# A change to a kernel

A Trainium2 kernel in Tile. Each change is traced through the code before it is run; then its result is given, and at the end why.

## The inputs

From the reference program:

~~~python
D_MODEL = 2048
BATCH = 1
SEQ = 256
DEPTH = 1
D_MIX = D_MODEL
SSD_WIDTH = D_MIX // 2
ATT_WIDTH = D_MIX - SSD_WIDTH
SSD_HEAD_DIM = 64
SSD_HEADS = SSD_WIDTH // SSD_HEAD_DIM
SSD_GROUPS = 2
SSD_STATE = 128
SSD_CHUNK = 128
CONV_WIDTH = 4
CONV_CH = SSD_WIDTH + 2 * SSD_GROUPS * SSD_STATE
ATT_HEAD_DIM = 64
ATT_HEADS = ATT_WIDTH // ATT_HEAD_DIM
ATT_KV_HEADS = 4
ATT_GROUP = ATT_HEADS // ATT_KV_HEADS
KV_WIDTH = ATT_KV_HEADS * ATT_HEAD_DIM
CMP_BLOCK = 32
CMP_STRIDE = 16
CMP_HIDDEN = 256
SEL_BLOCK = 64
N_SELECT = 16
WINDOW = 512
Q_BLOCK = 128
N_BRANCH = 3
ROPE_THETA = 500000.0
ROPE_DIM = ATT_HEAD_DIM // 4
D_FF = -((-8 * D_MODEL) // (3 * 256)) * 256
NORM_EPS = 1e-6
NEG_INF = -1e30
FORCE_SCORE = 1e4
IN_WIDTHS = (SSD_WIDTH, CONV_CH, SSD_HEADS, ATT_WIDTH, KV_WIDTH, KV_WIDTH, KV_WIDTH, KV_WIDTH, KV_WIDTH, KV_WIDTH, ATT_HEADS * N_BRANCH)
D_IN = sum(IN_WIDTHS)
D_MIX_2 = D_MODEL
D_FOX = D_MIX_2 // 2
D_HGRN = D_MIX_2 - D_FOX
FOX_HEADS = 8
def setup_inputs(seed=0):
    out = dict(first_inputs(seed))
    for name, value in second_inputs(seed + 1).items():
        if name != "x":
            out[name + "_2"] = value
    return out
def setup_inputs(seed=0):
    import zlib
    import numpy as np
    out = dict(_drawn_inputs(seed))
    spreads = {}
    factors = {'conv_b': 2.723,
     'cmp_pe_k': 8.0,
     'g_mix_pre_2': 2.698,
     'g_hgrn_out_2': 34.892,
     'g_mix_post_2': 32.732,
     'g_ffn_pre_2': 41.439,
     'conv_b_2': 40.329,
     'g_ffn_post_2': 187.303,
     'g_ple_in_2': 189.705,
     'g_ple_post_2': 200.0}
    for name, (base, spread) in spreads.items():
        noise = np.random.default_rng([zlib.crc32(name.encode()), seed]).standard_normal(out[name].shape)
        drawn = base * np.exp(spread * noise) if base else spread * noise
        out[name] = jnp.asarray(drawn.astype(out[name].dtype))
    for name, factor in factors.items():
        out[name] = (out[name] * factor).astype(out[name].dtype)
    return out
~~~

## The kernel

This version passes the check below. Parts that the changes do not touch are left out, as marked.

~~~python
from contextlib import ExitStack
import numpy as np
import concourse.bass as bass
import concourse.tile as tile
from concourse import mybir
F32 = mybir.dt.float32
F32R = mybir.dt.float32r
U32 = mybir.dt.uint32
AF = mybir.ActivationFunctionType
OP = mybir.AluOpType
AX = mybir.AxisListType
T = 256
D = 2048
KD = D // 128
FF = 5632
NF = FF // 128
EPS = 1e-6
NEG = -1e30
HEADS = 16
# ... lines 20 to 27 stand in the diff
def _columns(table, spec):
    at = 0
    for name, n in spec:
        table[name] = (at, at + n)
        at += n
    return at
N_PAR = _columns(PAR, [
# ... lines 35 to 41 stand in the diff
    ("ident", 128), ("tri", 128), ("ones", 128), ("after", 128), ("cos", 16), ("sin", 16),
    ("causal", 256), ("cmp_bias", 30), ("cmp_keep", 30), ("diag8", 8), ("hg", 768),
])
def constants():
    c = np.zeros((128, N_CST), np.float32)
    def put(name, a):
        lo, hi = CST[name]
        c[:len(a), lo:hi] = np.asarray(a, np.float32).reshape(len(a), hi - lo)
    i = np.arange(128)
# ... lines 51 to 71 left out
    put("hg", hg)
    return c
class Net:
    def __init__(self, ctx, tc, a, out):
        self.tc, self.nc, self.a, self.out = tc, tc.nc, a, out
        self.fix = ctx.enter_context(tc.tile_pool(name="fix", bufs=1))
# ... lines 78 to 86 stand in the diff
        return (eng or self.nc.vector).tensor_tensor(out, x, y, op=op)
    def stt(self, out, x, s, y, op0, op1, **kw):
        return self.nc.vector.scalar_tensor_tensor(out, x, s, y, op0=op0, op1=op1, **kw)
    def ts(self, out, x, s1, s2, op0, op1=None, eng=None):
        kw = {} if op1 is None else {"op1": op1}
        return (eng or self.nc.vector).tensor_scalar(out, x, s1, s2, op0=op0, **kw)
    def mm(self, out, l, r, start=True, stop=True):
        return self.nc.tensor.matmul(out, l, r, start=start, stop=stop, skip_group_check=True)
    def slot(self, shape, name, dt=F32, tag="keep"):
        return self.big.tile(shape, dt, name=name, tag=tag, bufs=SLOTS[tag][0])
    def small(self, shape, name):
        return self.wk.tile(shape, F32, name=name, tag="m1", bufs=6)
    def bank(self, shape, name="m", tag="a"):
        return self.mp.tile(shape, F32, name=name, tag=tag, bufs=BANKS[tag])
    def reserve(self, t):
# ... lines 102 to 108 stand in the diff
    def cst(self, name, rows=128):
        lo, hi = CST[name]
        return self.cst_t[:rows, lo:hi]
    def operand(self, n, name, tag="keep"):
        per = SLOTS[tag][1] // 2
        tiles = [self.slot([128, per, 2, T], f"{name}{i}", F32R, tag) for i in range(-(-n // per))]
        return [tiles[k // per][:, k % per] for k in range(n)]
    def hidden(self, name):
        return self.operand(28, name) + self.operand(16, name + "w", "work")
    def split(self, xs, k, x, gain=None):
        t = xs[k]
        if gain is None:
            self.act(t[:, 0], x)
            self.tt(t[:, 1], x, t[:, 0].bitcast(F32), OP.subtract)
        else:
            self.act(t[:, 0], x, scale=gain)
            self.stt(t[:, 1], x, gain, t[:, 0].bitcast(F32), OP.mult, OP.subtract)
    def weights(self, src, n):
        nc = self.nc
        raw = self.ring.tile([128, RING], F32, name="raw", tag="raw", bufs=4)
        hi = self.ring.tile([128, RING], F32R, name="hi", tag="hi")
        lo = self.ring.tile([128, RING], F32R, name="lo", tag="lo")
# ... lines 131 to 137 left out
    def lin_b(self, src, ft, ks, xs, step):
        ps = self.st.tile([128, 2, T], F32, name="psb", tag="st")
        k0, last = ks[0], ks[-1]
        for at in range(k0, last + 1, step):
            n = min(step, last + 1 - at)
            with self.urgent():
                hi, lo = self.weights(src[ft, :, at:at + n, :], n * 128)
# ... lines 145 to 150 left out
    def lead_b(self, src, n, xs, feed=None):
        ps = [self.st.tile([128, 2, T], F32, name=f"psl{f}", tag="st") for f in range(n)]
        for at in range(0, KD, 2):
            if feed:
                feed(at)
            with self.urgent():
                hi, lo = self.weights(src[:n, :, at:at + 2, :].rearrange("f p k c -> p f (k c)"), n * 256)
# ... lines 158 to 164 left out
    def joined(self, ps):
        c = self.wk.tile([128, T], F32, name="jc", tag="jc")
        self.act(c, ps[:, 1])
        m = self.wk.tile([128, T], F32, name="jm", tag="jm")
        self.tt(m, ps[:, 0], c, OP.add)
        return m
    def lin_a(self, src, c, w, xs, step, ps=None):
        if ps is None:
            ps = [self.st.tile([128, 512], F32, name=f"psa{i}", tag="st") for i in range(2)]
        for at in range(0, len(xs), step):
# ... lines 175 to 185 stand in the diff
                    self.mm(p, xh, l, start=False, stop=False)
                    self.mm(p, xl, h, start=False, stop=k == len(xs) - 1)
        return ps
    def scaled(self, out, ps, r):
        self.turn ^= 1
        if self.turn:
            self.act(out, ps, scale=r)
        else:
            self.ts(out, ps, r, None, OP.mult)
    def chunk(self, src, c, w, xs, step, r, dst):
        ps = self.lin_a(src, c, w, xs, step)
        lo, hi = c * w, (c + 1) * w
        with self.urgent():
            for b, e, t, at in dst:
                x, y = max(lo, b), min(hi, e)
                if x < y:
                    for i in range(2):
                        self.scaled(t[:, i, at + x - b:at + y - b], ps[i][:, x - lo:y - lo], r[:, i:i + 1])
    def sum_squares(self, acc, k, x, scale=1.0):
        if k == 0:
            self.act(acc, x, AF.Square, scale=scale)
        else:
            sq = self.wk.tile([128, T], F32, name="sq", tag="sq", bufs=2)
            self.act(sq, x, AF.Square, scale=scale)
# ... lines 210 to 216 stand in the diff
        if n > 16:
            self.act(r, m, AF.Ln)
            self.act(r, r, AF.Exp, scale=-0.5)
        else:
            self.tt(r, m, self.mhalf[:, :n], OP.pow, self.nc.gpsimd)
        self.tt(q, r, r, OP.mult)
        self.stt(q, q, -0.5, m, OP.mult, OP.mult)
        self.stt(r, q, 1.5, r, OP.add, OP.mult)
        return r
    def across(self, acc, name, tag):
        p = self.bank([128, T], name, tag) if tag else self.st.tile([128, T], F32, name=name, tag="st")
        self.mm(p, self.cst("ones"), acc)
# ... lines 229 to 236 stand in the diff
            self.mm(p[:, i:i + 1], rb[:1, i * 128:(i + 1) * 128], self.cst("ones", 1)[:, :1])
        r = self.fix.tile([128, 2], F32, name=name, tag="rcol", bufs=2)
        self.nc.vector.tensor_copy(r, p)
        return r
    def flip(self, out, x):
        self.nc.tensor.transpose(out, x, self.cst("ident")[:x.shape[0], :x.shape[0]])
    def moved(self, out, ps):
        self.turn ^= 1
        if self.turn:
            self.act(out, ps)
        else:
            self.nc.vector.tensor_copy(out, ps)
    def load(self):
        nc = self.nc
        self.par_t = self.fix.tile([128, N_PAR], F32, name="par")
        self.cst_t = self.fix.tile([128, N_CST], F32, name="cst")
        self.h = self.fix.tile([128, KD, T], F32, name="h")
        self.mhalf = self.fix.tile([128, 16], F32, name="mhalf")
        nc.vector.memset(self.mhalf, -0.5)
        with self.urgent():
            nc.sync.dma_start(self.par_t[:, :16], self.a["par"][:, :16])
    def first_operand(self):
        self.acc = self.fix.tile([128, T], F32, name="acc0", tag="acc", bufs=2)
        self.xs = self.operand(KD, "xs", "operand")
        def feed(k):
            nc = self.nc
# ... lines 263 to 270 stand in the diff
        return feed
    def feature_tile(self, out, src, ft, xs, rb):
        ps = self.lin_b(src, ft, range(KD), xs, 8)
        with self.urgent():
            self.tt(out, self.joined(ps), rb, OP.mult)
    def cmp_columns(self):
        self.kc = self.slot([128, 4, T], "kc")
        for ft in range(4):
            self.feature_tile(self.kc[:, ft], self.a["w_cmp"], ft, self.xs, self.rb)
# ... lines 280 to 291 stand in the diff
        nc, a = self.nc, self.a
        g = []
        for v in range(2):
            pe = self.par("pe_v" if v else "pe_k").rearrange("p (a k) -> p a k", a=2)
            g0 = self.slot([128, 2, 2, 16, 16], f"g0{v}", tag="work")
# ... lines 297 to 311 left out
        for at in range(0, 16, 4):
# ... lines 313 to 335 left out
    def cmp_tables(self):
        nc = self.nc
        hid, w2 = self.compressed()
        p = self.bank([128, 4, 16], "kcmp")
        for k in range(2):
            self.mm(p.rearrange("p g i -> p (g i)"), w2[:, 0, k].rearrange("p a d -> p (a d)"), hid[:, k, :64],
                    start=k == 0, stop=k == 1)
        self.kb = self.fix.tile([128, 4, 2, 15], F32, name="kb")
        nc.gpsimd.memset(self.kb, 0.0)
        for s in range(2):
            nc.vector.tensor_copy(self.kb[s * 64:(s + 1) * 64, :, s], p[s * 64:(s + 1) * 64, :, :N_CMP])
        self.vb = []
        hv = hid[:, :, 64:].rearrange("p k (g i) -> p k g i", g=4)
        for half in range(2):
            p = self.bank([120, 64], "vcmp")
            hh = self.small([128, 2, 2, 4, 15], "hh")
            for k in range(2):
                nc.vector.tensor_copy(hh[:, k], hv[:, k, 2 * half:2 * half + 2, None, :N_CMP].to_broadcast([128, 2, 4, 15]))
            for k in range(2):
                self.mm(p, hh[:, k].rearrange("p g j i -> p (g j i)"), w2[:, 1, k, 0], start=k == 0, stop=k == 1)
            v = self.small([120, 64], "vc")
            nc.vector.tensor_copy(v, p)
            vb = self.misc[:120, 512 * half:512 * half + 512].rearrange("p (h d) -> p h d", h=8)
            self.tt(vb, v[:, None, :].to_broadcast([120, 8, 64]),
                    self.cst("diag8", 120)[:, :, None].to_broadcast([120, 8, 64]), OP.mult)
            self.vb.append(vb)
# ... lines 362 to 368 left out
    def rope(self, dst, src, n, tag):
        c = self.cst("cos").rearrange("p (a d) -> p a d", a=2)[:, :, None, :].to_broadcast([128, 2, n, 8])
        s = self.cst("sin").rearrange("p (a d) -> p a d", a=2)[:, :, None, :].to_broadcast([128, 2, n, 8])
        t = [self.small([128, 2, 16, 8], f"rp{i}")[:, :, :n] for i in range(4)]
        x1, x2 = src[:, :, :, 0:8], src[:, :, :, 8:16]
        self.tt(t[0], x1, c, OP.mult)
        self.tt(t[1], x2, s, OP.mult)
        self.tt(t[2], x2, c, OP.mult)
        self.tt(t[3], x1, s, OP.mult)
        for d in dst:
            self.tt(d[:, :, :, 0:8], t[0], t[1], OP.subtract)
            self.tt(d[:, :, :, 8:16], t[2], t[3], OP.add)
    def flipped_pairs(self, src, name):
        out = self.slot([128, 8, T], name)
        for j in range(0, 8, 2):
            p = self.bank([128, 2, 2, 128], "fl", "b")
            for q in range(2):
                for i in range(2):
# ... lines 387 to 408 stand in the diff
        for i in range(2):
            p = self.bank([128, 16, 15], "cs")
            for j in range(8):
                self.mm(p[:, 2 * j:2 * j + 2], qu[:, j, i * 128:(i + 1) * 128], self.kb[:, j // 2])
            s = self.small([128, 16, 15], "cmps")
            mx = self.small([128, 16], "cmpm")
            bias = self.cst("cmp_bias").rearrange("p (a i) -> p a i", a=2)[:, i, None, :].to_broadcast([128, 16, 15])
            keep = self.cst("cmp_keep").rearrange("p (a i) -> p a i", a=2)[:, i, None, :].to_broadcast([128, 16, 15])
            self.tt(s, p, bias, OP.add)
            nc.vector.tensor_reduce(mx, s, axis=AX.X, op=OP.max)
            self.tt(s, s, mx[:, :, None].to_broadcast([128, 16, 15]), OP.subtract)
            self.act(s, s, AF.Exp, scale=0.125)
            nc.vector.tensor_reduce(mx, s, axis=AX.X, op=OP.add)
            nc.vector.reciprocal(mx, mx)
            self.tt(mx, mx, self.gate[:, i, :, 0], OP.mult)
            self.tt(s, s, keep, OP.mult)
            self.tt(s, s, mx[:, :, None].to_broadcast([128, 16, 15]), OP.mult)
            pt = self.bank([120, 2, 128], "cpt", "b")
            for half in range(2):
                self.flip(pt[:, half], s[:, 8 * half:8 * half + 8].rearrange("p h i -> p (h i)"))
            t = self.misc[:120, 1024 + 256 * i:1280 + 256 * i].rearrange("p (a t) -> p a t", a=2)
            self.moved(t, pt)
            self.pc.append(t)
# ... lines 432 to 435 left out
    def nsa_group(self, g, i, ma):
# ... lines 437 to 442 left out
        for q in range(2):
            scores = self.slot([128, 2, 2, T], "ns", tag="work")
            st = self.small([128, 2, 2, 2], "nst")
            for j in range(2):
# ... lines 447 to 450 left out
                for r in range(2):
                    x, lo, s = scores[:, j, r, :n], st[:, 0, j, r:r + 1], st[:, 1, j, r:r + 1]
# ... lines 453 to 479 left out
    def to_operand(self, xs, k0, src, gain=None):
        for j in range(0, 8, 2):
            p = self.bank([128, 2, 2, 128], "fl", "b")
            for q in range(2):
                for i in range(2):
                    self.flip(p[:, q, i], src[:, i, (j + q) * 128:(j + q + 1) * 128])
            for q in range(2):
                x = p[:, q].rearrange("p a b -> p (a b)")
                self.split(xs, k0 + j + q, x, None if gain is None else gain[:, j + q:j + q + 1])
    def ssd_columns(self):
        a = self.a
        cw = self.par("conv_w").rearrange("p (f j) -> p f j", j=4)
        cb = self.par("conv_b")
        self.xc = self.slot([128, 8, T], "xc")
        self.bc = self.slot([128, 4, T], "bc", tag="work")
        feed = self.first_operand()
        lead = self.lead_b(a["w_xbc"], 3, self.xs, feed)
        for ft in range(12):
            u = self.wk.tile([128, T], F32, name="cu", tag="cv", bufs=3)
            if ft < 3:
                with self.urgent():
                    m = self.joined(lead[ft])
                    if ft == 0:
                        self.rb = self.norm(self.acc, "n0", "c")
                        self.r = self.columns(self.rb, "r0", "c")
                    self.tt(u, m, self.rb, OP.mult)
            else:
                self.feature_tile(u, a["w_xbc"], ft, self.xs, self.rb)
            y = self.xc[:, ft] if ft < 8 else self.bc[:, ft - 8]
            with self.urgent():
                self.act(y, u, AF.Identity, scale=cw[:, ft, 3:4], bias=cb[:, ft:ft + 1])
                for s in range(1, 4):
                    self.stt(y[:, s:], u[:, :T - s], cw[:, ft, 3 - s:4 - s], y[:, s:], OP.mult, OP.add)
            if ft % 4 == 3:
# ... lines 514 to 523 stand in the diff
        def row(name):
            return self.par(name)[:, None, :].to_broadcast(n)
        x, e, q, s2 = (self.small(n, f"dt_{s}") for s in "xeqs")
        self.dt = self.fix.tile(n, F32, name="dt")
        self.tt(x, self.ug[:, :, 48:64], row("dt_bias"), OP.add)
        self.stt(e, x, -1.0, x, OP.mult, OP.min)
        self.act(e, e, AF.Exp)
        self.ts(q, e, 2.0, None, OP.add)
# ... lines 532 to 539 left out
        self.stt(self.dt, q, 2.0, x, OP.mult, OP.add)
        al = self.fix.tile([128, 16], F32, name="al")
        self.act(al, self.par("a_log"), AF.Exp)
        self.adt = self.fix.tile(n, F32, name="adt")
        self.stt(self.adt, self.dt, -1.0, al[:, None, :].to_broadcast(n), OP.mult, OP.mult)
        p = self.bank([128, 3, 16], "ac")
        for c in range(2):
            self.mm(p[:, c], self.cst("tri"), self.adt[:, c])
# ... lines 548 to 556 stand in the diff
            for f in range(0, 8, 4):
# ... lines 558 to 564 stand in the diff
        for g in range(2):
            self.flip(p[:, g], self.bc[:, g, :128])
        self.misc2 = self.slot([128, 2048], "misc2")
        bt = self.misc2[:, 512:768].rearrange("p (g s) -> p g s", g=2)
# ... lines 569 to 575 stand in the diff
            self.mm(p, bt[:, g], xd[:, 8 * g:8 * g + 8].rearrange("p h d -> p (h d)"))
            self.moved(st[:, g], p)
        self.state = st
        p = self.bank([128, 2, 2, 128], "cb")
        for g in range(2):
            for c in range(2):
                s = slice(c * 128, (c + 1) * 128)
                self.mm(p[:, g, c], self.bc[:, g, s], self.bc[:, 2 + g, s])
        self.cbm = self.misc2[:, :512].rearrange("p (g s) -> p g s", g=4)
# ... lines 585 to 630 stand in the diff
        self.tt(h, h, ps[:, 1], OP.add)
    def ffn_hidden(self, gate, up):
        self.act(gate, gate, AF.Silu)
        v = self.wk.tile([128, T], F32, name="hv", tag="hv")
        self.tt(v, gate, up, OP.mult)
        return v
    def block1(self):
        a = self.a
        self.load()
        self.ssd_columns()
        self.att_columns([0])
        self.ssd_steps()
        self.ssd_tokens()
# ... lines 644 to 665 stand in the diff
            with self.urgent():
                self.add_to_h(ft, ps)
# ... lines 668 to 673 stand in the diff
                if ft == 0:
                    rb = self.norm(acc, "n1", "c")
                g = self.joined(pg)
                self.tt(g, g, rb, OP.mult)
                self.act(g, g, AF.Silu)
            pu = self.lin_b(a["w_up"], ft, range(KD), xs, 8)
            with self.urgent():
                u = self.joined(pu)
# ... lines 682 to 685 left out
    def between(self, hs):
# ... lines 687 to 689 left out
        acc = self.fix.tile([128, T], F32, name="acc2", tag="acc", bufs=2)
        acc_w = self.fix.tile([128, T], F32, name="acc3", tag="acc", bufs=2)
        self.xs = self.operand(KD, "x2", "operand")
        for ft in range(KD):
# ... lines 694 to 722 left out
    def hgrn_head(self, h, f, q):
# ... lines 724 to 730 left out
        self.act(t, t, AF.Ln, bias=1.0)
# ... lines 732 to 769 left out
        st = w[:, :2].rearrange("p a b -> p (a b)")[:, :384].rearrange("p (c t) -> p c t", c=3)
# ... lines 771 to 814 left out
    def fox(self, ms):
# ... lines 816 to 824 left out
        self.act(t, t, AF.Ln, bias=1.0)
        self.stt(uf, uf, 0.0, t, OP.min, OP.subtract)
        scale = 128.0 ** -0.5
        self.ts(uf, uf, -(128.0 ** 0.5), None, OP.mult)
        lo, hi = CST["tri"][0], CST["ones"][1]
        tri2, tri = self.cst_t[:, lo:hi], self.cst("tri")
        mask = self.cst("causal")
        for h in range(8):
# ... lines 833 to 844 left out
            st = self.small([128, 2, 2], "fst")
            for c, (b, e, m) in enumerate(((0, 128, mask[:, 128:]), (128, 384, mask))):
                nc.vector.tensor_tensor_reduce(p[:, b:e], ps[:, b:e], m, op0=OP.add, op1=OP.min, scale=-scale,
                                               scalar=3e38, accum_out=st[:, 0, c:c + 1])
                self.act(p[:, b:e], p[:, b:e], AF.Exp, scale=-1.0, bias=st[:, 0, c:c + 1],
                         accum_out=st[:, 1, c:c + 1])
# ... lines 851 to 853 left out
            pt = self.bank([128, 3, 128], "fpt", "b")
            for c in range(3):
                self.flip(pt[:, c], p[:, 128 * c:128 * c + 128])
            t = w[:, :384]
            self.moved(t, pt.rearrange("p a b -> p (a b)"))
            o = self.bank([128, T], "fo", "c")
            v = self.fv[:, :, 128 * h:128 * h + 128]
            self.mm(o, v[:, 0], t[:, :256], stop=False)
            self.mm(o[:, 128:], v[:, 1], t[:, 256:], start=False)
            self.split(ms, h, o)
    def add_normed(self, y, acc, name, xs, gain, acc2):
        rb = self.norm(acc, name)
        for k in range(KD):
            t = self.wk.tile([128, T], F32, name="jm", tag="jm")
            h = self.h[:, k]
            self.tt(t, y[k], rb, OP.mult)
            self.tt(h, h, t, OP.add)
            self.split(xs, k, h, gain[:, k:k + 1])
            self.sum_squares(acc2, k, h)
    def wide(self, name, tag="keep"):
        t = [self.slot([128, 8, T], f"{name}{i}", tag=tag) for i in range(2)]
        return [x[:, k] for x in t for k in range(8)]
    def column(self, name):
        return self.fix.tile([128, T], F32, name=name, tag="acc", bufs=2)
    def project(self, pr, c, tags):
        ps = [self.bank([128, 512], f"pj{c}{i}", t) for i, t in enumerate(tags)]
        return self.lin_a(self.a["w_proj"], c, 512, pr, 2, ps)
    def mixed(self):
        a = self.a
        self.hgrn()
        ms = self.operand(8, "mf")
# ... lines 885 to 889 left out
        ms = ms + self.operand(8, "mh")
        self.to_operand(ms, 8, self.ob)
        for ft in range(KD):
# ... lines 893 to 896 left out
        acc = self.column("acc4")
        for ft in range(KD):
# ... lines 899 to 905 left out
    def ffn2(self, mix, acc):
        a = self.a
        xs, acc2 = self.operand(KD, "xg", "operand"), self.column("acc5")
        with self.urgent():
            self.add_normed(mix, acc, "n4", xs, self.par("ffn_pre"), acc2)
        cw = self.par("conv_w2").rearrange("p (f j) -> p f j", j=3)
        cb = self.par("conv_b2")
        hs = self.hidden("hg")
        rb, gate = None, None
        lead = self.lead_b(a["w_up2"], 3, xs)
        for n in range(2 * NF):
            ft = n // 2 + NF * (n % 2)
            ps = lead[n] if n < len(lead) else self.lin_b(a["w_up2"], n, range(KD), xs, 8)
            with self.urgent():
                if rb is None:
                    rb = self.norm(acc2, "n5")
                u = self.joined(ps)
                self.tt(u, u, rb, OP.mult)
                y = self.wk.tile([128, T], F32, name="cv", tag="cv", bufs=3)
                self.act(y, u, AF.Identity, scale=cw[:, ft, 2:3], bias=cb[:, ft:ft + 1])
                for s in (1, 2):
                    self.stt(y[:, s:], u[:, :T - s], cw[:, ft, 2 - s:3 - s], y[:, s:], OP.mult, OP.add)
                if n % 2 == 0:
                    self.act(y, y, AF.Silu)
# ... lines 930 to 934 left out
        acc = self.column("acc6")
        for ft in range(KD):
# ... lines 937 to 943 left out
    def block2(self):
        a, nc = self.a, self.nc
        mix, acc = self.mixed()
# ... lines 947 to 952 left out
        ff, acc = self.ffn2(mix, acc)
# ... lines 954 to 963 left out
        xs, acc2 = self.operand(KD, "xp"), self.column("acc7")
        with self.urgent():
            self.add_normed(ff, acc, "n6", xs, self.par("ple_in"), acc2)
        rows = self.slot([128, 2048], "rows")
        nc.scalar.dma_start(rows, a["row"])
        ss = self.fix.tile([128, 2, 4], F32, name="ess")
        eg = [self.slot([128, 2, 1024], f"eg{i}") for i in range(1)] + [late]
        r = None
        ht = []
        for c in range(4):
            ps = self.lin_a(a["w_pg"], c, 512, xs, 2)
            with self.urgent():
                if r is None:
                    r = self.columns(self.norm(acc2, "n7"), "r7")
                for i in range(2):
                    g = self.slot([128, 512], "sig", tag="work")
                    self.act(g, ps[i], AF.Sigmoid, scale=r[:, i:i + 1])
                    e = eg[c // 2][:, i, 512 * (c % 2):512 * (c % 2) + 512]
                    self.tt(e, g, early[c][i] if c < 2 else e, OP.mult)
                    self.act(g, e, AF.Square, accum_out=ss[:, i, c:c + 1])
                    self.tt(e, e, rows[:, 512 * c:512 * c + 512], OP.mult, nc.gpsimd)
            if c < 2:
                t = self.slot([128, 2, 1024], f"ht{c}", tag="operand" if c else "keep")
                ht.append(t)
# ... lines 988 to 994 left out
        with self.urgent():
            nc.vector.tensor_reduce(s, ss, axis=AX.X, op=OP.add)
            r = self.rsqrt(s, 2, "n8r", 1.0 / D)
            for c in range(4):
                for i in range(2):
                    at = slice(512 * (c % 2), 512 * (c % 2) + 512)
# ... lines 1001 to 1011 left out
def tiles_b(w, cols):
    w = w[:, cols]
    k, n = w.shape
    return np.ascontiguousarray(w.reshape(k // 128, 128, n // 128, 128).transpose(2, 1, 0, 3))
def tiles_a(w, width):
    k, n = w.shape
    return np.ascontiguousarray(w.reshape(k // 128, 128, n // width, width).transpose(2, 1, 0, 3))
def by_feature(v):
    return np.asarray(v).reshape(-1, 128).T
def layout(i):
    i = {k: np.asarray(v) for k, v in i.items()}
    p = np.zeros((128, N_PAR), np.float32)
    def put(name, v):
        lo, hi = PAR[name]
        p[:, lo:hi] = v
    for name, key in (("attn", "attn_norm_w"), ("ffn", "ffn_norm_w"), ("final", "final_norm_w"),
                      ("mix_pre", "g_mix_pre_2"), ("mix_post", "g_mix_post_2"), ("ffn_pre", "g_ffn_pre_2"),
                      ("ffn_post", "g_ffn_post_2"), ("ple_in", "g_ple_in_2"),
                      ("conv_b", "conv_b"), ("ssd_norm", "ssd_norm_w"), ("conv_b2", "conv_b_2")):
        put(name, by_feature(i[key]))
    put("conv_w", i["conv_w"][0].reshape(4, 12, 128).transpose(2, 1, 0).reshape(128, 48))
    put("conv_w2", i["conv_w_2"][0].reshape(3, 88, 128).transpose(2, 1, 0).reshape(128, 264))
# ... lines 1034 to 1050 stand in the diff
    d["cmp_w2"] = np.ascontiguousarray(np.broadcast_to(w2, (2, 128, 2, 2, 64)))
    for key in ("w_out", "w_gate", "w_up", "w_down"):
        d[key] = tiles_b(i[key][0], slice(None))
    w = i["w_in_2"][0]
    d["w_fq"], d["w_fk"] = tiles_b(w, slice(0, 1024)), tiles_b(w, slice(1024, 2048))
    d["w_fv"] = tiles_a(w[:, 2048:3080], 344)
    d["w_hq"], d["w_hf"] = tiles_b(w, slice(3080, 4104)), tiles_b(w, slice(4104, 5128))
    d["w_hi"], d["w_hg"] = tiles_a(w[:, 5128:6152], 512), tiles_a(w[:, 6152:], 512)
# ... lines 1059 to 1065 left out
def kernel(**inputs):
    import concourse.bacc as bacc
    from concourse.bass_utils import run_bass_kernel_spmd
    arrays = layout(inputs)
    nc = bacc.Bacc("TRN2", target_bir_lowering=False, num_devices=1)
    a = {n: nc.dram_tensor(n, v.shape, F32, kind="ExternalInput").ap() for n, v in arrays.items()}
    out = nc.dram_tensor("out", [2, 128, D], F32, kind="ExternalOutput").ap()
    with tile.TileContext(nc, schedule_with_timeline_sim=True) as tc, ExitStack() as ctx:
# ... lines 1074 to 1077 stand in the diff
~~~

## The check

Each version is built for the chip and then run in the instruction-level simulator with its race detector on. The run must end, and the outputs must be finite and agree with the reference within bounds. A version can fail by a data race, a semaphore race, a deadlock, NaN or inf, wrong values, a read of memory that it has not written, or a refusal by the build. The simulator fills memory that was never written with NaN and refuses most reads of bytes that still belong to an earlier tile. Tile gives a tile its slot at its first write; tiles of one tag take their slots in the order in which the code first writes them, while other ready work may be reordered; a deadlock over slots is found when the kernel is built.

## Change 1, to the kernel above

~~~diff
--- before.py
+++ after.py
@@ -20,8 +20,9 @@
 N_CMP = 15
 WA = 424
 RING = 1024
-LATE = 6
-BANKS = {"a": 2, "b": 1, "c": 1}
+Q = {"z": 4000, "ws": 4000, "wa": 4000}
+LATE = 12
+BANKS = {"a": 2, "b": 2, "c": 1}
 SLOTS = {"keep": (7, 8), "operand": (4, 8), "work": (8, 4)}
 PAR = {}
 CST = {}
@@ -35,7 +36,7 @@
     ("attn", 16), ("ffn", 16), ("final", 16), ("mix_pre", 16), ("mix_post", 16), ("ffn_pre", 16),
     ("ffn_post", 16), ("ple_in", 16),
     ("conv_w", 48), ("conv_b", 12), ("ssd_norm", 8), ("conv_w2", 264), ("conv_b2", 88),
-    ("pe_k", 32), ("pe_v", 32), ("dt_bias", 16), ("a_log", 16), ("d_skip", 16), ("b_fox", 8),
+    ("pe_k", 32), ("pe_v", 32), ("dt_bias", 16), ("a_log", 16), ("d_skip", 8), ("b_fox", 8),
     ("g_hgrn", 128),
 ])
 N_CST = _columns(CST, [
@@ -78,9 +79,9 @@
         self.big = ctx.enter_context(tc.tile_pool(name="big", bufs=1))
         self.ring = ctx.enter_context(tc.tile_pool(name="ring", bufs=3))
         self.wk = ctx.enter_context(tc.tile_pool(name="wk", bufs=2))
-        self.st = ctx.enter_context(tc.tile_pool(name="st", bufs=4, space=bass.MemoryType.PSUM))
+        self.st = ctx.enter_context(tc.tile_pool(name="st", bufs=8 - sum(BANKS.values()), space=bass.MemoryType.PSUM))
         self.mp = ctx.enter_context(tc.tile_pool(name="mp", bufs=2, space=bass.MemoryType.PSUM))
-        self.turn = 0
+        self.turn, self.ahead = 0, 4000
     def act(self, out, in_, f=AF.Copy, **kw):
         return self.nc.scalar.activation(out, in_, f, **kw)
     def tt(self, out, x, y, op, eng=None):
@@ -102,7 +103,7 @@
         t = t[:, 0, :1] if len(t.shape) == 3 else t[:, :1]
         self.nc.gpsimd.memset(t.bitcast(F32), 0.0)
     def urgent(self):
-        return self.tc.high_priority(offset=4000)
+        return self.tc.high_priority(offset=self.ahead)
     def par(self, name):
         lo, hi = PAR[name]
         return self.par_t[:, lo:hi]
@@ -175,11 +176,11 @@
             n = min(step, len(xs) - at)
             with self.urgent():
                 hi, lo = self.weights(src[c, :, at:at + n, :], n * w)
-            for j in range(n):
-                k = at + j
-                x = xs[k]
-                h, l = hi[:, j * w:(j + 1) * w], lo[:, j * w:(j + 1) * w]
-                for i in range(2):
+            for i in range(2):
+                for j in range(n):
+                    k = at + j
+                    x = xs[k]
+                    h, l = hi[:, j * w:(j + 1) * w], lo[:, j * w:(j + 1) * w]
                     p = ps[i][:, :w]
                     xh, xl = x[:, 0, i * 128:(i + 1) * 128], x[:, 1, i * 128:(i + 1) * 128]
                     self.mm(p, xh, h, start=k == 0, stop=False)
@@ -210,7 +211,8 @@
             self.tt(acc, acc, sq, OP.add, self.nc.vector if k == KD - 1 else self.nc.gpsimd)
     def rsqrt(self, p, n, name, scale, out=None):
         if n > 16:
-            r, m, q = out, self.small([128, n], name + "m"), self.small([128, n], name + "q")
+            r = out
+            m, q = (self.wk.tile([128, n], F32, name=name + x, tag="jm") for x in "mq")
         else:
             r, m, q = (self.fix.tile([128, n], F32, name=name + x, tag=f"rs{n}{x}", bufs=3) for x in "rmq")
         self.ts(m, p, scale, EPS, OP.mult, OP.add)
@@ -229,8 +231,8 @@
         return p
     def row(self, name):
         return self.fix.tile([128, T], F32, name=name, tag="rbc", bufs=2)
-    def norm(self, acc, name, tag=None):
-        return self.rsqrt(self.across(acc, name + "s", tag), T, name, 1.0 / D, self.row(name))
+    def norm(self, acc, name, tag=None, scale=1.0 / D):
+        return self.rsqrt(self.across(acc, name + "s", tag), T, name, scale, self.row(name))
     def columns(self, rb, name, tag=None):
         p = self.bank([128, 2], name, tag) if tag else self.st.tile([128, 2], F32, name=name, tag="st")
         for i in range(2):
@@ -263,8 +265,8 @@
             with self.urgent():
                 nc.sync.dma_start(self.h[:, k:k + 2], self.a["x"][:, k:k + 2])
                 if k == LATE:
-                    nc.scalar.dma_start(self.cst_t, self.a["cst"])
-                    nc.scalar.dma_start(self.par_t[:, 16:], self.a["par"][:, 16:])
+                    nc.sync.dma_start(self.cst_t, self.a["cst"])
+                    nc.sync.dma_start(self.par_t[:, 16:], self.a["par"][:, 16:])
                 for j in (k, k + 1):
                     self.split(self.xs, j, self.h[:, j], self.par("attn")[:, j:j + 1])
                     self.sum_squares(self.acc, j, self.h[:, j])
@@ -280,12 +282,14 @@
     def att_columns(self, chunks):
         if 0 in chunks:
             self.ug = self.fix.tile([128, 2, 72], F32, name="ug")
+            self.uq = self.slot([128, 2, 1024], "uq")
+            self.dst = [(0, 72, self.ug, 0), (72, 1096, self.uq, 0)]
+        elif 2 in chunks:
             self.uk = self.slot([128, 2, 512], "uk", tag="work")
-            self.dst = [(0, 72, self.ug, 0), (72, 584, self.uk, 0)]
+            self.dst.append((1096, 1608, self.uk, 0))
         else:
-            self.uq = self.slot([128, 2, 1024], "uq")
             self.uv = self.slot([128, 2, 512], "uv", tag="work")
-            self.dst += [(584, 1608, self.uq, 0), (1608, 2120, self.uv, 0)]
+            self.dst.append((1608, 2120, self.uv, 0))
         for c in chunks:
             self.chunk(self.a["w_att"], c, WA, self.xs, 2, self.r, self.dst)
     def compressed(self):
@@ -387,22 +391,20 @@
                     self.flip(p[:, q, i], src[:, i, (j + q) * 128:(j + q + 1) * 128])
             self.moved(out[:, j:j + 2].rearrange("p a b -> p (a b)"), p.rearrange("p a b c -> p (a b c)"))
         return out
-    def nsa_operands(self):
-        nc = self.nc
+    def nsa_queries(self):
         self.gates()
-        self.misc = self.slot([128, 2048], "misc")
+        qu = self.flipped_pairs(self.uq, "qu")
+        q = self.uq.rearrange("p a (n d) -> p a n d", n=16)
+        self.rope([q], q, 16, "q")
+        self.qt = self.flipped_pairs(self.uq, "qt")
+        self.cmp_scores(qu)
+    def nsa_keys(self):
         kd = self.slot([128, 2, 8, 2, 64], "kd")
         src = self.uk.rearrange("p a (n d) -> p a n d", n=8)
         for i in range(2):
             self.moved(kd[:, i], src[:, i, :, None, :].to_broadcast([128, 8, 2, 64]))
         self.rope([kd[:, :, :, 0], kd[:, :, :, 1]], src, 8, "k")
         self.kt = self.flipped_pairs(kd.rearrange("p a n c d -> p a (n c d)"), "kt")
-        qu = self.flipped_pairs(self.uq, "qu")
-        self.cmp_tables()
-        self.cmp_scores(qu)
-        q = self.uq.rearrange("p a (n d) -> p a n d", n=16)
-        self.rope([q], q, 16, "q")
-        self.qt = self.flipped_pairs(self.uq, "qt")
     def cmp_scores(self, qu):
         nc = self.nc
         self.pc = []
@@ -514,10 +516,6 @@
                 y = self.xc[:, ft - 3:ft + 1] if ft < 8 else self.bc
                 y = y.rearrange("p a b -> p (a b)")
                 self.act(y, y, AF.Silu)
-    def z_columns(self):
-        self.z = self.slot([128, 2, 1024], "z")
-        for c in range(2):
-            self.chunk(self.a["w_z"], c, 512, self.xs, 2, self.r, [(0, 1024, self.z, 0)])
     def ssd_steps(self):
         nc = self.nc
         n = [128, 2, 16]
@@ -548,9 +546,8 @@
         self.mm(p[:, 2], self.cst("after"), self.adt[:, 0])
         self.acum = self.fix.tile([128, 3, 16], F32, name="acum")
         nc.vector.tensor_copy(self.acum, p)
-        self.ea = self.fix.tile([128, 2, 16], F32, name="ea")
-        self.act(self.ea, self.acum[:, 1:3], AF.Exp)
-        self.tt(self.ea[:, 1], self.ea[:, 1], self.dt[:, 0], OP.mult)
+        self.ea = self.fix.tile([128, 16], F32, name="ea")
+        self.act(self.ea, self.acum[:, 2], AF.Exp)
     def ssd_tokens(self):
         self.xt = self.slot([128, 2, 1024], "xt")
         for c in range(2):
@@ -558,7 +555,9 @@
                 p = self.bank([128, 4, 128], "fl", "b")
                 for j in range(4):
                     self.flip(p[:, j], self.xc[:, f + j, c * 128:(c + 1) * 128])
-                self.moved(self.xt[:, c, f * 128:(f + 4) * 128], p.rearrange("p a b -> p (a b)"))
+                self.tt(self.xt[:, c, f * 128:(f + 4) * 128].rearrange("p (h d) -> p h d", d=64),
+                        p.rearrange("p a (h d) -> p (a h) d", d=64),
+                        self.dt[:, c, 2 * f:2 * f + 8, None].to_broadcast([128, 8, 64]), OP.mult)
     def ssd_states(self):
         nc = self.nc
         p = self.bank([128, 2, 128], "fl", "b")
@@ -569,7 +568,7 @@
         self.moved(bt, p)
         xd = self.slot([128, 16, 64], "xdd", tag="work")
         self.tt(xd, self.xt[:, 0].rearrange("p (h d) -> p h d", h=16),
-                self.ea[:, 1, :, None].to_broadcast([128, 16, 64]), OP.mult)
+                self.ea[:, :, None].to_broadcast([128, 16, 64]), OP.mult)
         st = self.slot([128, 2, 512], "stt", tag="work")
         for g in range(2):
             p = self.bank([128, 512])
@@ -585,46 +584,60 @@
         self.tt(self.cbm, p.rearrange("p g c l -> p (g c) l"), self.cst("tri")[:, None, :].to_broadcast([128, 4, 128]), OP.mult)
     def ssd_mix(self):
         nc = self.nc
-        self.y = self.slot([128, 2, 1024], "y")
+        self.y = self.slot([128, 8, T], "y")
         for c in range(2):
-            self.tt(self.y[:, c].rearrange("p (h d) -> p h d", h=16),
-                    self.xt[:, c].rearrange("p (h d) -> p h d", h=16),
-                    self.par("d_skip")[:, :, None].to_broadcast([128, 16, 64]), OP.mult, nc.gpsimd)
-        for c in range(2):
+            at = slice(128 * c, 128 * c + 128)
             for g in range(2):
-                yp = self.bank([128, 8, 64], "yp", "c")
+                yp = self.bank([128, 4, 128], "yp", "c")
                 dec = self.slot([128, 8, 128], "dec", tag="work")
+                er = self.slot([128, 4, 128], "er", tag="work") if c else None
                 for q in range(2):
                     ap = self.bank([128, 4, 128], "ar")
                     d = dec[:, 4 * q:4 * q + 4]
                     for j in range(4):
                         h = 8 * g + 4 * q + j
                         self.mm(ap[:, j], self.adt[:, c, h:h + 1].to_broadcast([128, 128]), self.cst("tri"))
-                        self.ts(d[:, j], ap[:, j], self.acum[:, c, h:h + 1], 0.0, OP.subtract, OP.min)
-                    self.act(d, d, AF.Exp)
+                        a = self.acum[:, c, h:h + 1]
+                        if j < 2:
+                            self.ts(d[:, j], ap[:, j], a, 0.0, OP.subtract, OP.min)
+                        else:
+                            self.act(d[:, j], ap[:, j], AF.Relu, scale=-1.0, bias=a)
+                    self.act(d[:, :2], d[:, :2], AF.Exp)
+                    self.act(d[:, 2:], d[:, 2:], AF.Exp, scale=-1.0)
+                    if c:
+                        for s in range(2):
+                            rows = slice(64 * s, 64 * s + 64)
+                            self.act(er[rows, 2 * q:2 * q + 2], ap[rows].rearrange("p (a s) l -> p a s l", s=2)[:, :, s], AF.Exp)
+                    self.tt(d, d, self.cbm[:, 2 * g + c, None, :].to_broadcast([128, 4, 128]), OP.mult)
                     for j in range(4):
                         h = 8 * g + 4 * q + j
-                        self.stt(d[:, j], self.cbm[:, 2 * g + c], self.dt[:, c, h:h + 1], d[:, j], OP.mult, OP.mult)
-                        self.mm(yp[:, 4 * q + j], d[:, j], self.xt[:, c, 64 * h:64 * h + 64])
-                y = self.y[:, c, 512 * g:512 * (g + 1)]
-                self.tt(y, y, yp.rearrange("p h d -> p (h d)"), OP.add)
-                if c == 1:
-                    op = self.bank([128, 8, 64], "yo", "b")
-                    self.mm(op.rearrange("p h d -> p (h d)"), self.bc[:, 2 + g, 128:], self.state[:, g])
-                    t = dec[:, :4].rearrange("p a (b d) -> p (a b) d", d=64)
-                    self.tt(t, op, self.ea[:, 0, 8 * g:8 * g + 8, None].to_broadcast([128, 8, 64]), OP.mult)
-                    self.tt(y, y, t.rearrange("p h d -> p (h d)"), OP.add, nc.gpsimd)
-    def ssd_gate(self):
-        ss = self.fix.tile([128, 2], F32, name="yss")
-        for c in range(2):
-            self.act(self.z[:, c], self.z[:, c], AF.Silu)
-        for c in range(2):
-            y = self.y[:, c]
-            self.tt(y, y, self.z[:, c], OP.mult)
-            self.act(self.z[:, c], y, AF.Square, accum_out=ss[:, c:c + 1])
-        r = self.rsqrt(ss, 2, "yr", 1.0 / 1024)
-        for c in range(2):
-            self.scaled(self.y[:, c], self.y[:, c], r[:, c:c + 1])
+                        o = yp[64 * (j % 2):64 * (j % 2) + 64, 2 * q + j // 2]
+                        self.mm(o, self.xt[:, c, 64 * h:64 * h + 64], d[:, j])
+                for j in range(4):
+                    k = 4 * g + j
+                    self.stt(self.y[:, k, at], self.xc[:, k, at], self.par("d_skip")[:, k:k + 1], yp[:, j], OP.mult, OP.add)
+                if c:
+                    op = self.bank([128, 4, 128], "yo", "b")
+                    for j in range(4):
+                        self.mm(op[:, j], self.state[:, g, 128 * j:128 * j + 128], self.bc[:, 2 + g, 128:])
+                    self.tt(er, er, op, OP.mult)
+                    y = self.y[:, 4 * g:4 * g + 4, at]
+                    self.tt(y, y, er, OP.add, nc.gpsimd)
+    def ssd_gate(self, ms):
+        z = self.slot([128, 8, T], "z")
+        acc = self.column("acc8")
+        for ft in range(8):
+            self.feature_tile(z[:, ft], self.a["w_z"], ft, self.xs, self.rb)
+            if ft % 4 == 3:
+                v = z[:, ft - 3:ft + 1].rearrange("p a b -> p (a b)")
+                with self.urgent():
+                    self.act(v, v, AF.Silu)
+                    for k in range(ft - 3, ft + 1):
+                        y = self.y[:, k]
+                        self.tt(y, y, z[:, k], OP.mult)
+                        self.split(ms, k, y, self.par("ssd_norm")[:, k:k + 1])
+                        self.sum_squares(acc, k, y)
+        return self.norm(acc, "yn", None, 1.0 / 1024)
     def add_to_h(self, ft, ps):
         h = self.h[:, ft]
         self.tt(h, h, ps[:, 0], OP.add)
@@ -644,22 +657,26 @@
         self.ssd_states()
         self.ssd_mix()
         self.cmp_columns()
-        self.att_columns(range(1, 5))
-        self.nsa_operands()
-        self.z_columns()
-        self.ssd_gate()
+        self.misc = self.slot([128, 2048], "misc")
+        self.cmp_tables()
+        self.att_columns([1, 2])
+        self.nsa_queries()
+        self.att_columns([3, 4])
+        self.nsa_keys()
         ms = self.operand(8, "ms")
-        for t in (ms[0], ms[4]):
-            self.reserve(t)
-        self.to_operand(ms, 0, self.y, self.par("ssd_norm"))
+        rb = self.ssd_gate(ms)
         ma = [self.slot([128, 4, 2, T], f"ma{i}", F32R) for i in range(2)]
         self.nsa_attention(ma)
         ms = ms + [t[:, k] for t in ma for k in range(4)]
+        self.ahead = Q["ws"]
         for ft in range(KD):
             ps = self.lin_b(a["w_out"], ft, range(8), ms, 8)
             with self.urgent():
-                self.add_to_h(ft, ps)
+                m = self.joined(ps)
+                self.tt(m, m, rb, OP.mult)
+                self.tt(self.h[:, ft], self.h[:, ft], m, OP.add, self.nc.gpsimd)
         acc = self.fix.tile([128, T], F32, name="acc1", tag="acc", bufs=2)
+        self.ahead = Q["wa"]
         xs = self.operand(KD, "xf", "operand")
         for ft in range(KD):
             ps = self.lin_b(a["w_out"], ft, range(8, 16), ms, 8)
@@ -668,6 +685,7 @@
                 self.split(xs, ft, self.h[:, ft], self.par("ffn")[:, ft:ft + 1])
                 self.sum_squares(acc, ft, self.h[:, ft])
         hs = self.hidden("hs")
+        self.ahead = 4000
         for ft in range(NF):
             pg = self.lin_b(a["w_gate"], ft, range(KD), xs, 8)
             with self.urgent():
@@ -1034,17 +1052,18 @@
     for name, key in (("pe_k", "cmp_pe_k"), ("pe_v", "cmp_pe_v")):
         pe = i[key][0].reshape(16, 2, 64).transpose(2, 1, 0).reshape(64, 32)
         put(name, np.concatenate([pe, pe], 0))
-    for name, key in (("dt_bias", "dt_bias"), ("a_log", "a_log"), ("d_skip", "d_skip"), ("b_fox", "b_fox_f_2"),
+    for name, key in (("dt_bias", "dt_bias"), ("a_log", "a_log"), ("b_fox", "b_fox_f_2"),
                       ("g_hgrn", "g_hgrn_out_2")):
         put(name, np.broadcast_to(i[key][0][None], (128, i[key].shape[-1])))
+    put("d_skip", by_feature(np.repeat(i["d_skip"][0], 64)))
     d = {"x": np.ascontiguousarray(i["x"][0].reshape(T, KD, 128).transpose(2, 1, 0)), "par": p, "cst": constants()}
     w = i["w_in"][0]
     d["w_cmp"] = tiles_b(w, slice(3600, 4112))
     d["w_att"] = tiles_a(np.concatenate([
         w[:, 5136:5184], w[:, 2560:2576], np.zeros((D, 8), np.float32),
-        w[:, 4112:4368], w[:, 4624:4880], w[:, 2576:3600], w[:, 4368:4624], w[:, 4880:5136]], 1), WA)
+        w[:, 2576:3600], w[:, 4112:4368], w[:, 4624:4880], w[:, 4368:4624], w[:, 4880:5136]], 1), WA)
     d["w_xbc"] = tiles_b(w, slice(1024, 2560))
-    d["w_z"] = tiles_a(w[:, :1024], 512)
+    d["w_z"] = tiles_b(w, slice(0, 1024))
     d["cmp_w1"] = np.ascontiguousarray(
         np.stack([i["cmp_w1_k"][0], i["cmp_w1_v"][0]]).reshape(2, 16, 128, 256).transpose(0, 2, 1, 3))
     w2 = np.stack([i["cmp_w2_k"][0], i["cmp_w2_v"][0]]).reshape(2, 2, 128, 1, 64).transpose(0, 2, 1, 3, 4)
@@ -1074,4 +1093,4 @@
         kernel_body(ctx, tc, a, out)
     r = run_bass_kernel_spmd(nc, [arrays], core_ids=[0])
     return np.asarray(r.results[0]["out"]).reshape(1, T, D)
-TCKW = dict(schedule_with_timeline_sim=True)
+TCKW = {}
~~~

### Trace

1. Hunks in order.
- Constants: `LATE` 6 to 12, and `BANKS` b 1 to 2.
- `d_skip` 16 to 8 columns.
- `st` becomes `8 - sum(BANKS.values())` buffers, and `self.ahead` feeds `urgent`.
- `lin_a` swaps its i and j loops.
- `rsqrt` with n > 16 takes m and q from `wk` tag `"jm"` instead of tag `m1`.
- `norm` gains a scale.
- The loads of cst and par move to the sync queue.
- `att_columns` is cut in three, with uq before uk.
- `nsa_operands` splits into queries and keys.
- `ea` shrinks to [128,16], and `xt` is premultiplied by dt.
- `ssd_mix` is feature-major and adds `er` (work).
- `ssd_gate` uses `feature_tile`, `ms` and `acc8`.
- `block1` is reordered, with the rms factor applied after `w_out`.
- The `d_skip`, `w_att` and `w_z` layouts change, and `TCKW` is emptied.

2. Feed. `lead_b` calls `feed(at)` for at = 0, 2, ..., 14, so `k == LATE` with 12 is met once. The `attn` gains are in `par_t[:, :16]`, loaded in `load`. `cst("ones")` is first read by `norm` after the lead, so Tile orders that read behind the DMA. This closes.

3. PSUM count. BANKS is 2+2+1 = 5 and st is 3, total 8 banks. `lead_b` with n = 3 makes three tiles of [128,2,256] fp32 = 2 KiB, which fill all of `st`. In `ssd_columns` the norm passes tag `"c"`, so it needs no st bank there. In `ffn2` the norm passes no tag; this is kept for step 9.

4. `lin_a` swap. For i = 0, k runs at..at+n-1, with start only at k == 0 and stop only at the last k. For i = 1 the same holds in `ps[1]`, another bank. The sums are the same. Closed by `p = ps[i][:, :w]`.

5. Attention columns. WA = 424 gives chunk 0 = 0..424, 1 = 424..848, 2 = 848..1272, 3 = 1272..1696, 4 = 1696..2120. ug is 0..72 (chunk 0). uq is 72..1096, complete after chunk 2. uk is 1096..1608 (chunks 2 and 3). uv is 1608..2120 (chunks 3 and 4). `nsa_queries` reads ug and uq after chunk 2, and `nsa_keys` reads uk after chunk 4. The host order 48+16+8, 1024, 256+256, 256+256 agrees.

6. SSD algebra. With j < 2, d = exp(min(ap - a, 0)). With j >= 2, d = exp(-relu(a - ap)), which is the same. Head 8g+4q+j goes to feature tile 4g+2q+j//2, half j%2, which is what `yp[64 * (j % 2)..., 2 * q + j // 2]` writes. `er` splits (a s) the same way and covers both halves and both q before `tt(er, er, op)`. Every matmul here is a single closed group with its own start. dt sits in xt once, and the skip uses `xc`, which lacks dt, with `d_skip` repeated 64 times by feature. The values agree.

7. keep slots (7 of 8 KiB). The order is xc, uq, xt, misc2, y, kc, misc. Then qu, qt and kd can take the slots of xc, xt and misc2, all dead after `ssd_mix`. kt can take kc's. When z and the two ms tiles are live, so are y, misc, qt and kt, which makes seven. `ma` then waits for y and z, both finished in `ssd_gate`. This fits on the printed lines; the left-out body of `nsa_attention` is not judged.

8. The `jm` tag. How many tiles of it live at once at the first norm? The pool is `tile_pool(name="wk", bufs=2)`, and `joined` asks for `tag="jm"` without its own bufs, as does the new line `m, q = (self.wk.tile([128, n], F32, name=name + x, tag="jm") for x in "mq")`. So there are 2 slots. Run `ssd_columns` at ft = 0:
- `m = self.joined(lead[ft])` has `self.tt(m, ps[:, 0], c, OP.add)` as its first write and takes slot A.
- `self.rb = self.norm(self.acc, "n0", "c")` calls `rsqrt` with n = 256 > 16. `self.ts(m, p, scale, EPS, ...)` is the first write of n0m and takes slot B.
- The Ln and Exp activations write r, which is a `rbc` row.
- `self.tt(q, r, r, OP.mult)` is the first write of n0q and needs a third slot.
What can free A? Its only reader is `self.tt(u, m, self.rb, OP.mult)`, which reads rb after its last write, `self.stt(r, q, 1.5, r, ...)`, and that write reads q. What can free B? Its last reader is `self.stt(q, q, -0.5, m, ...)`, which comes after q's first write. Both releases stand behind q. Could the norm take its tiles before the joined one? No: tiles of one tag are first written in code order, and `joined` comes first. Priorities do not alter that. The old code drew m and q from `m1` with 6 buffers, so the ring is new. It closes into a cycle.

9. `ffn2`. The three lead tiles hold all 3 st banks. `rb = self.norm(acc2, "n5")` asks for a fourth st tile, so lead[0] must be released by `joined`. But joined's m is the third `jm` tile in code order, after n5m and n5q. n5m's first write reads the st tile that cannot be given. Joined's m may not be written before them, and `self.tt(m, ps[:, 0], c, OP.add)` is the last read of lead[0]. This is a second cycle, of the same class, later in the code.

10. Other norm calls. In `w_gate` and in `add_normed` the norm precedes the jm user and does not hold a joined tile, so m and q fit in two slots. `ssd_gate` ends in a norm with no joined tile outstanding behind it. These close.

11. Remaining operands. GpSimd gets `self.tt(self.h[:, ft], ..., m, ...)` and `self.tt(y, y, er, ...)`, all in SBUF, so the rule that GpSimd cannot reach PSUM (the Trainium skill, PSUM page) is kept. VectorE's `tt(er, er, op)` and the y `stt` each have one PSUM tensor input, as that page requires. `column("acc8")` is the second of two acc buffers. Nothing found.

12. Weighing. Step 8 is met on every schedule and in the first projection, before any value could differ. Step 9 is the same kind of fault, later. No race or value fault was found ahead of them. The forecast is that the build reports a deadlock over the `jm` slots at the norm n0.

Verdict before the run: it deadlocks (chance of passing: 4 in 100).

### Result

The version deadlocked.

~~~text
DeadlockException: Deadlock detected!
Tile n0q_330 (needed by I-334, InstTensorTensor from kernel.py::88) is waiting for a slot of tag 'jm' of pool 'wk' (bufs=2); all of that tag's slots are held by jm_324, n0m_329.
Tile psb_424 (needed by I-431, InstMatmult from kernel.py::95) is waiting for a slot of tag 'st' of pool 'st' (bufs=3); all of that tag's slots are held by psb_368, psl1_87, psl2_88.
Tile jc_413 (needed by I-414, InstActivation from kernel.py::86) is waiting for a slot of tag 'jc' (without tag= or offset=, a tile's tag is its name) of pool 'wk' (bufs=2); all of that tag's slots are held by jc_348, jc_358.
Tile hi_503 (needed by I-506, InstActivation from kernel.py::86) is waiting for a slot of tag 'hi' (without tag= or offset=, a tile's tag is its name) of pool 'ring' (bufs=3); all of that tag's slots are held by hi_426, hi_448, hi_481.
Tile raw_612 (needed by I-615, InstDMACopy from kernel.py::135) is waiting for a slot of tag 'raw' (without tag= or offset=, a tile's tag is its name) of pool 'ring' (bufs=4); all of that tag's slots are held by raw_502, raw_535, raw_557, raw_590.
If the tiles on a line above must be live at the same time, raise bufs= for their tag or give some of them another tag.
  line 1092, in kernel: with tile.TileContext(nc, schedule_with_timeline_sim=True) as tc, ExitStack() as ctx:
~~~

## Trying a fix

Step 8 found this: `jm_324` and `n0m_329` fill the two `jm` slots, so `n0q_330` has none. Here both temporaries leave that tag, since step 9's `n5q` would otherwise still precede the joined tile that frees `lead[0]`; `m1` already provides six slots.

~~~diff
--- before.py
+++ after.py
@@ -213,5 +213,5 @@
         if n > 16:
             r = out
-            m, q = (self.wk.tile([128, n], F32, name=name + x, tag="jm") for x in "mq")
+            m, q = (self.small([128, n], name + x) for x in "mq")
         else:
             r, m, q = (self.fix.tile([128, n], F32, name=name + x, tag=f"rs{n}{x}", bufs=3) for x in "rmq")
~~~

At `n0` the joined tile holds one `jm` slot while m and q use `m1`, so no slot waits on its own reader. No space is added. At `n5` three leads still fill `st`, but the joining instructions are now free to run first and release `lead[0]`. The remaining risks are that reordering, left-out lines that expect four `st` banks, and later faults in the large rewrite that this deadlock hid. Chance of passing: 72 in 100.

The patched version passed the check.

The pass confirms that moving both temporaries off `jm` breaks the cycle at `n0`, and that three `st` banks suffice at `n5`; the patched version was not run on a chip. It cures the fault and adds no order by hand. It gives up one line of the change: m and q again share six `m1` slots with the small tiles. No run tested `n5` alone.

## Why change 1 failed

The rule is Tile's: tiles of one tag are first written in code order, and a slot returns only after its tile's last use. A tile whose last use needs a later tile of the same tag therefore needs a slot beside it. Before the change the norm drew m and q from `m1`, so a joined tile held across the call competed with neither.

On a chip. The build stops while the instructions are being ordered, so no program exists and nothing reaches a chip.

The trace in hindsight. The forecast was right, and step 8 decided it. Step 9's second cycle, in `ffn2`, was not reported by the failing build and never ran alone. The patched version keeps three `st` banks and the untagged `self.norm(acc2, "n5")`, and passes: with m and q off `jm`, the joining instructions wait for neither of them and can free `lead[0]` first. The pass also bears out the values of step 6 within the check's bounds, and shows that the `keep` slots of step 7 suffice, the left-out body of `nsa_attention` included.

To carry over. When a helper's temporaries move to a tag that its callers also use, count at each call the caller's tiles of that tag whose last use needs the helper's result, plus the helper's simultaneous ones, against `bufs`. Do the same for PSUM tiles held across the call when a pool shrinks, and ask whether the instructions that free them can run first.
